# A change to a kernel

A Trainium2 kernel in Tile for eight cores. Each change is traced through the code before it is run; then its result is given, and at the end why.

## The inputs

From the reference program:

~~~python
D_MODEL = 1024
BATCH = 1
SEQ = 1024
DEPTH = 1
GRID_W = 64
Q_BLOCK = 128
ROPE_THETA = 10000.0
EPS = 1e-6
MLA_HEADS = 8
MLA_NOPE_DIM = 64
MLA_ROPE_DIM = 32
MLA_V_DIM = 64
Q_LORA_RANK = 256
KV_LORA_RANK = 128
GQA_HEADS = 8
GQA_KV_HEADS = 2
GQA_HEAD_DIM = 64
IN_COLS = (Q_LORA_RANK, KV_LORA_RANK, MLA_ROPE_DIM,
           GQA_HEADS * GQA_HEAD_DIM, GQA_KV_HEADS * GQA_HEAD_DIM, GQA_KV_HEADS * GQA_HEAD_DIM)
D_IN = sum(IN_COLS)
MLA_OUT = MLA_HEADS * MLA_V_DIM
GQA_OUT = GQA_HEADS * GQA_HEAD_DIM
D_MIX = MLA_OUT + GQA_OUT
D_FF = 2816
N_MOD = 9
kernel_name = "hybrid_mla_gqa_macaron_adaln_encoder"
_drawn_inputs = setup_float32
def setup_float32(seed: int = 0) -> dict:
    key = jax.random.key(0)
    ks = jax.random.split(key, 24)
    D, L = D_MODEL, DEPTH
    def w(k, shape, fan_in, mult=1.0):
        return jax.random.normal(k, shape, jnp.float32) * (fan_in ** -0.5) * mult
    def gain(k, shape):
        return 1.0 + 0.02 * jax.random.normal(k, shape, jnp.float32)
    return {
        "x": jax.random.normal(ks[0], (BATCH, SEQ, D), jnp.float32),
        "c": jax.random.normal(ks[1], (BATCH, D), jnp.float32),
        "w_ada": w(ks[2], (L, D, N_MOD * D), D, 0.5),
        "b_ada": 0.02 * jax.random.normal(ks[3], (L, N_MOD * D), jnp.float32),
        "g_ffn1": gain(ks[4], (L, D)),
        "w1_gu": w(ks[5], (L, D, 2 * D_FF), D),
        "w1_down": w(ks[6], (L, D_FF, D), D_FF),
        "g_mix": gain(ks[7], (L, D)),
        "w_in": w(ks[8], (L, D, D_IN), D),
        "g_q_lat": gain(ks[9], (L, Q_LORA_RANK)),
        "w_uq": w(ks[10], (L, Q_LORA_RANK, MLA_HEADS * (MLA_NOPE_DIM + MLA_ROPE_DIM)), Q_LORA_RANK),
        "g_kv_lat": gain(ks[11], (L, KV_LORA_RANK)),
        "w_ukv": w(ks[12], (L, KV_LORA_RANK, MLA_HEADS * (MLA_NOPE_DIM + MLA_V_DIM)), KV_LORA_RANK),
        "g_qhead": gain(ks[13], (L, GQA_HEAD_DIM)),
        "g_khead": gain(ks[14], (L, GQA_HEAD_DIM)),
        "g_out_mla": gain(ks[15], (L, MLA_OUT)),
        "g_out_gqa": gain(ks[16], (L, GQA_OUT)),
        "w_out": w(ks[17], (L, D_MIX, D), D_MIX),
        "g_ffn2": gain(ks[18], (L, D)),
        "w2_gu": w(ks[19], (L, D, 2 * D_FF), D),
        "w2_down": w(ks[20], (L, D_FF, D), D_FF),
        "g_final": gain(ks[21], (D,)),
    }
def setup_float32(seed=0):
    import zlib
    import numpy as np
    out = dict(_drawn_inputs(seed))
    spreads = {}
    factors = {'g_ffn1': 8.0,
     'g_mix': 8.0,
     'g_q_lat': 8.0,
     'g_kv_lat': 8.0,
     'g_qhead': 8.0,
     'g_khead': 8.0,
     'g_out_mla': 64.0,
     'g_out_gqa': 64.0,
     'g_ffn2': 22.379,
     'g_final': 7.561}
    for name, (base, spread) in spreads.items():
        noise = np.random.default_rng([zlib.crc32(name.encode()), seed]).standard_normal(out[name].shape)
        drawn = base * np.exp(spread * noise) if base else spread * noise
        out[name] = __import__('jax').numpy.asarray(drawn.astype(out[name].dtype))
    for name, factor in factors.items():
        out[name] = (out[name] * factor).astype(out[name].dtype)
    return out
def setup_inputs():
    return {k: jnp.asarray(v).astype(jnp.bfloat16) for k, v in setup_float32(0).items()}
~~~

## The kernel

This version passes the check below. Parts that the changes do not touch are left out, as marked.

~~~python
import numpy as np
import ml_dtypes
import concourse.bass as bass
import concourse.tile as tile
from concourse import mybir
from concourse.libnrt import PhysicalAddress, logical_to_physical_core_id, get_dma_mask_from_physical
BF = mybir.dt.bfloat16
F32 = mybir.dt.float32
HF = mybir.dt.float16
I32 = mybir.dt.int32
AF = mybir.ActivationFunctionType
ALU = mybir.AluOpType
# ... lines 13 to 42 left out
def kernel(tc, ins, outs):
    nc = tc.nc
    V, S, G, PE = nc.vector, nc.scalar, nc.gpsimd, nc.tensor
# ... lines 46 to 48 left out
    root = ExitStack()
    with root:
        root.enter_context(tc.manual_schedule(engines={POOL, mybir.EngineType.SP}))
        def pool(name, bufs=1, **kw):
            return root.enter_context(tc.sbuf_pool(name=name, bufs=bufs, **kw))
        per = pool("per")
        ring = pool("ring", bufs=11)
        def wtile(name):
            return ring.tile([128, 4096], BF, name=name, tag="w")
        ident = per.tile([128, 128], BF, name="ident")
        identh = per.tile([128, 128], HF, name="identh")
        identf = per.tile([128, 128], F32, name="identf")
        onesh = per.tile([128, 128], HF, name="onesh")
        onesb = per.tile([128, 1], BF, name="onesb")
        rows2 = per.tile([32, 128], BF, name="rows2")
        rows = per.tile([128, 128], BF, name="rows")
        vecT = per.tile([128, 107], F32, name="vecT")
        modT = per.tile([128, 72], F32, name="modT")
        gt1 = per.tile([128, 8], F32, name="gt1")
        gt2 = per.tile([128, 8], F32, name="gt2")
        Am = per.tile([128, 8], F32, name="Am")
        A2 = per.tile([128, 8], F32, name="A2")
        A1 = per.tile([128, 8], F32, name="A1")
        qgT = [per.tile([128, 4, 128], HF, name=f"qgT{q}") for q in range(2)]
        qmT = [per.tile([128, 4, 128], HF, name=f"qmT{q}") for q in range(2)]
        rope = per.tile([128, 192], F32, name="rope")
        gq = per.tile([128, 64], BF, name="gq")
        gk = per.tile([128, 64], BF, name="gk")
# ... lines 77 to 84 stand in the diff
        wsrc = per.tile([128, 512], BF, name="wsrc")
        w_uq = per.tile([128, 2, 768], BF, name="w_uq")
        w_uk = per.tile([128, 8, 128], BF, name="w_uk")
        w_ukv = per.tile([128, 8, 2, 64], BF, name="w_ukv")
        kT_m = per.tile([128, 8, 8, 128], HF, name="kT_m")
        v_m = per.tile([128, 8, 8, 65], BF, name="v_m")
        kT_g = per.tile([128, 8, 2, 128], HF, name="kT_g")
        v_g = per.tile([128, 8, 2, 65], BF, name="v_g")
        mg1 = per.tile([128, 8, 16], F32, name="mg1")
        mg2 = per.tile([128, 8, 24], F32, name="mg2")
# ... lines 95 to 114 stand in the diff
        early = early_cm.__enter__()
        cT = early.tile([128, 1], BF, name="cT")
        xT = early.tile([128, 8, 128], BF, name="xT")
        yrecv = early.tile([128, 8, 128], HF, name="yrecv")
        xp = early.tile([128, 1024], BF, name="xp")
        xo = early.tile([128, 1024], BF, name="xo")
        V.memset(wsrc[:], 0.0)
        warm_act = small.tile([128, 1], F32, name="warm_act")
        S.dma_start(out=cT[:], in_=ins["c"][0, :].unsqueeze(1))
        S.activation(warm_act[:], wsrc[:, 0:1], AF.Tanh)
        nc.sync.dma_start(out=wada[:, 0:2048], in_=ins["w_ada"][0, :, 0:2048])
        pid = nc.sync.partition_id()
        par = pid % 2
        nc.sync.dma_start(out=xo[:], in_=ins["x"][0, bass.ds(par * 128, 128), :])
        nc.sync.dma_start(out=xp[:], in_=ins["x"][0, bass.ds((1 - par) * 128, 128), :])
        def load_rows(eng, t, lo, n, ap):
            eng.dma_start(out=t[lo:lo + n, :], in_=ap.rearrange("(r p) -> r p", p=128))
        G.dma_start(out=ident[:], in_=ident_d[:, :])
        load_rows(G, rows, 0, 72, ins["b_ada"][0, :])
        load_rows(G, rows, 72, 8, ins["g_ffn1"][0, :])
# ... lines 135 to 137 left out
        def load_w1(lst, nm, base, i, gate=False):
            t = wtile(f"w1{nm}{i}")[:].rearrange("p (k f) -> p k f", k=8)[:, :, :g1w[i]]
            if gate:
                G.memset(t[0:1, 0, 0:1], 0.0)
            nc.sync.dma_start(out=t, in_=ins["w1_gu"][0, :, bass.ds(par * HALF + (base + g1o[i]), g1w[i])].rearrange("(k p) f -> p k f", p=128))
            lst.append(t)
        load_w1(wa1, "a", 0, 0)
        def loads_2():
            load_w1(wb1, "b", 2816, 0, True)
            for i in range(1, 4):
                load_w1(wa1, "a", 0, i)
                load_w1(wb1, "b", 2816, i)
                if i == 1:
                    nc.sync.dma_start(out=wada[:, 2048:5120], in_=ins["w_ada"][0, :, 2048:5120])
            load_rows(nc.sync, rows2, 0, 8, ins["g_mix"][0, :])
            load_rows(nc.sync, rows2, 8, 8, ins["g_ffn2"][0, :])
            load_rows(nc.sync, rows2, 16, 4, ins["g_out_mla"][0, :])
            load_rows(nc.sync, rows2, 20, 4, ins["g_out_gqa"][0, :])
            load_rows(nc.sync, rows2, 24, 2, ins["g_q_lat"][0, :])
            load_rows(nc.sync, rows2, 26, 1, ins["g_kv_lat"][0, :])
            for i in range(3):
                n = min(4, 11 - 4 * i)
                t = wtile(f"w1d{i}")[:].rearrange("p (k f) -> p k f", k=4)[:, :n, :]
                nc.sync.dma_start(out=t, in_=ins["w1_down"][0, i * 512:i * 512 + n * 128, :].rearrange("(k p) f -> p k f", p=128))
# ... lines 162 to 183 left out
        ps1 = ps1_cm.__enter__()
        def bank(p, dt=F32, name="bk"):
            return p.tile([128, 512] if dt == F32 else [128, 1024], dt, name=name, tag="bk")
# ... lines 187 to 195 left out
        def ada(lo, n, gath, stream, ps=None):
            ps = ps if ps is not None else bank(ps1)
# ... lines 198 to 205 left out
        def warm(n, ps=None):
            ps = ps if ps is not None else bank(ps1)
            for _ in range(n):
                PE.matmul(ps[:], lhsT=wsrc[:, 0:128], rhs=wsrc[:], start=True, stop=True)
# ... lines 210 to 252 left out
        def glu(ps, dst):
            th = tmp.tile([128, 256], F32, name="th", tag="th")
            u = tmp.tile([128, 256], F32, name="u", tag="u")
            S.activation(th[:], ps[:, 0:256], AF.Tanh, scale=0.5)
            V.scalar_tensor_tensor(u[:], th[:], 1.0, ps[:, 0:256], op0=ALU.add, op1=ALU.mult)
            V.scalar_tensor_tensor(dst, u[:], 1.0 / 32, ps[:, 256:512], op0=ALU.mult, op1=ALU.mult)
# ... lines 259 to 262 left out
        for i in range(4):
            if i == 0:
# ... lines 265 to 269 left out
                for cc_ in range(2):
                    glu(p2[cc_], act1[:, cc_, :])
                ch = 2
                continue
            for cc_ in range(3):
                ps = bank(ps1)
                up1(ps, wa1[i], 0, cc_)
                up1(ps, wb1[i], 256, cc_)
                glu(ps, act1[:, ch, :])
# ... lines 279 to 281 left out
        psv = bank(ps1, BF)
        PE.transpose(psv[:, :27], rows2[:27, :], ident[:27, :27])
        V.tensor_copy(vecT[:, 80:107], psv[:, :27])
        mods(16, 24, mg2)
        V.tensor_scalar(gt1[:], modT[:, 16:24], 8.0, None, op0=ALU.mult)
        V.scalar_tensor_tensor(Am[:], modT[:, 32:40], 1.0, vecT[:, 80:88], op0=ALU.add, op1=ALU.mult)
        shm, gtm, sh2 = modT[:, 24:32], modT[:, 40:48], modT[:, 48:56]
        for q in range(2):
            psx = bank(ps1, BF)
            for j in range(4):
                PE.transpose(psx[:, j * 128:(j + 1) * 128], xo[:, (q * 4 + j) * 128:(q * 4 + j + 1) * 128], ident[:])
            S.copy(xT[:, q * 4:q * 4 + 4, :], psx[:, :512].rearrange("p (j t) -> p j t", j=4))
        ysend = early.tile([128, 8, 128], HF, name="ysend")
        order = tc.manual_schedule(engines={mybir.EngineType.PE})
        order.__enter__()
        def down1(j, lo, ps, o, start, stop):
            for k in range(11):
                PE.matmul(ps[:, o:o + 128], lhsT=wd1[k // 4][:, k % 4, j * 128:(j + 1) * 128], rhs=act1[:, k, lo:lo + 128], start=(start and k == 0), stop=(stop and k == 10))
        for qs in ((0, 1), (2,), (3,)):
            pd = {q: bank(ps1) for q in qs}
            for ks in (range(9), (9, 10)):
                for q in qs:
                    for e in range(2):
                        for k in ks:
                            PE.matmul(pd[q][:, e * 128:e * 128 + 128], lhsT=wd1[k // 4][:, k % 4, (2 * q + e) * 128:(2 * q + e + 1) * 128], rhs=act1[:, k, 0:128],
                                      start=(e == 0 and k == 0), stop=(e == 1 and k == 10))
            for q in qs:
                (V.tensor_copy if q % 2 else S.copy)(ysend[:, 2 * q:2 * q + 2, :], pd[q][:, :256].rearrange("p (e t) -> p e t", e=2))
        with tc.collective(replica_groups=GROUPS, shared_outs=[yrecv[:]], sems=1, stream="y1") as cc:
            (s,) = cc.sems
            for arm in tc.SwitchCoreId([POOL], n=128):
                cc.remote_dma(yrecv[:], ysend[:], remote_sem=s, **_peer(arm, (arm.logical % 8) ^ 1))
            loads_3()
            cc.wait_inc(s, 16, acquire=[yrecv[:]])
# ... lines 316 to 350 stand in the diff
        def own1(j):
            b, o = slot[j]
            down1(j, 128, own[b], o, o == 0, False)
        def add1(b, js):
            n_ = 128 * len(js)
            PE.matmul(own[b][:, :n_], lhsT=identh[:], rhs=yrecv[:, js[0]:js[0] + len(js), :], start=False, stop=True)
# ... lines 357 to 362 stand in the diff
        add1(1, (2, 3))
        own1(4)
        own1(5)
        for j in range(4):
            n1.stat(j)
# ... lines 368 to 372 left out
        for j in (4, 5, 6):
            n1.stat(j)
        warm(2, wb1_)
        n1.stat(7)
        early_cm.__exit__(None, None, None)
        wa2, wb2, wd2 = [], [], []
        w2q = []
        for i in range(6):
            n = min(512, 2816 - 512 * i)
            for lst, base, nm in ((wa2, 0, "a"), (wb2, 2816, "b")):
                w2q.append((lst, f"w2{nm}{i}", n, ins["w2_gu"][0, :, base + i * 512:base + i * 512 + n].rearrange("(k p) f -> p k f", p=128)))
        def load_w2(n_tiles, gate=False):
            for _ in range(n_tiles):
                lst, nm, n, src = w2q.pop(0)
                t = wtile(nm)[:].rearrange("p (k f) -> p k f", k=8)[:, :, :n]
                if gate:
                    G.memset(t[0:1, 0, 0:1], 0.0)
                    gate = False
                nc.sync.dma_start(out=t, in_=src)
                lst.append(t)
        def loads_4():
# ... lines 394 to 400 stand in the diff
                t = wtile(f"w2d{i}")[:].rearrange("p (k f) -> p k f", k=4)[:, :n, :]
# ... lines 402 to 407 stand in the diff
        GSq = mid.tile([128, 64], HF, name="GSq")
        GCk = mid.tile([128, 64], F32, name="GCk")
        GSk = mid.tile([128, 64], F32, name="GSk")
        def halves(ap, w):
            return ap.rearrange("p (b s w) -> p b s w", b=2, s=2)
        def table(gc, gs, g):
            V.tensor_tensor(gc[:], rope[:, 0:64], g[:], op=ALU.mult)
            for s_ in range(2):
                V.tensor_tensor(halves(gs[:], 16)[:, :, s_, :], halves(rope[:, 64:128], 16)[:, :, s_, :], halves(g[:], 16)[:, :, 1 - s_, :], op=ALU.mult)
        vsg = mid.tile([128, 2, 65], BF, name="vsg")
        ksg = mid.tile([64, 2, 128], HF, name="ksg")
        vsm = mid.tile([128, 8, 65], BF, name="vsm")
        ksm = mid.tile([96, 8, 128], HF, name="ksm")
        kpe = mid.tile([128, 128], HF, name="kpe")
        mBg = mid.tile([128, 136], HF, name="mBg")
        mBm = mid.tile([128, 136], HF, name="mBm")
        qgn = mid.tile([128, 8, 64], HF, name="qgn")
        qmn = mid.tile([128, 800], HF, name="qmn")
        sj = mid.tile([128, 256], BF, name="sj")
        ada3 = []
        psa = bank(ps1)
# ... lines 429 to 435 stand in the diff
        G.memset(kpe[:], 0.0)
        G.memset(mBg[:], 0.0)
        G.memset(mBm[:], 0.0)
        G.memset(qmn[:, 768:800], 0.0)
        G.tensor_copy(w_uk[:, :, 0:64], w_ukv[:, :, 0, :])
        V.tensor_scalar(gq[:], gq[:], 0.125, None, op0=ALU.mult)
        table(GCq, GSq, gq)
        def rope_sum(E, t1, t2, src, H, D, C, Sn):
            w = D // 4
            E.tensor_tensor(t1, src, C.unsqueeze(1).to_broadcast([128, H, D]), op=ALU.mult)
            def v5(ap, s_):
                return ap.rearrange("p h (b s w) -> p h b s w", b=2, s=2)[:, :, :, s_, :]
            for s_ in range(2):
                sn = Sn.rearrange("p (b s w) -> p b s w", b=2, s=2)[:, :, s_, :].unsqueeze(1).to_broadcast([128, H, 2, w])
                E.tensor_tensor(v5(t2, s_), v5(src, 1 - s_), sn, op=ALU.mult)
            return t1, t2
        def f32t(nm, H, D, tag=None, dt=F32):
            if tag is not None:
                return mid.tile([128, H * D], dt, name=nm, tag=tag)[:].rearrange("p (h d) -> p h d", h=H)
            return mid.tile([128, H, D], dt, name=nm)[:]
        C32, S32 = rope[:, 128:160], rope[:, 160:192]
        ssk = mid.tile([128, 2], F32, name="ssk")
# ... lines 458 to 470 stand in the diff
        ksq = f32t("ksq", 2, 64, "pa")
        S.activation(ksq, kv3, AF.Square, scale=0.125)
        S.copy(zk2, kv3)
        S.copy(vsg[:, :, 0:64], pzk[:, 128:256].rearrange("p (h d) -> p h d", h=2))
        V.tensor_reduce(ssk[:], ksq, axis=AX.X, op=ALU.add)
        V.tensor_scalar(ssk[:], ssk[:], EPS, None, op0=ALU.add)
        rpow(rsk[:], ssk[:], 2)
        tk1, tk2 = rope_sum(V, f32t("tk1", 2, 64), f32t("tk2", 2, 64), zk2, 2, 64, GCk[:], GSk[:])
        V.tensor_tensor(tk1, tk1, tk2, op=ALU.add)
        kn = mid.tile([128, 2, 64], HF, name="kn")
# ... lines 481 to 491 stand in the diff
        ssl = mid.tile([128, 2], F32, name="ssl")
        rsl = mid.tile([128, 2], F32, name="rsl")
        q_copy(0)
        S.activation(sj[:, 0:128], pzl[:, 0:128], AF.Square, scale=128 ** -0.5, accum_out=ssl[:, 0:1])
        S.copy(zl2[:], pzl[:, 0:128])
        S.copy(zp2, pzl[:, 128:160].unsqueeze(1))
        t1, t2 = f32t("ta1", 8, 64, "ta1", HF), f32t("ta2", 8, 64, "ta2", HF)
        def q_stat(q):
            hh = slice(q * 4, q * 4 + 4)
            V.tensor_reduce(ssq[:, hh], qsq[q], axis=AX.X, op=ALU.add)
            V.tensor_scalar(ssq[:, hh], ssq[:, hh], EPS, None, op0=ALU.add)
        def q_rs(q):
            hh = slice(q * 4, q * 4 + 4)
            rpow(rsq[:, hh], ssq[:, hh], 4)
        def q_rot(q):
            hh = slice(q * 4, q * 4 + 4)
            rope_sum(V, t1[:, hh, :], t2[:, hh, :], zq2[:, hh, :], 4, 64, GCq[:], GSq[:])
            V.tensor_tensor(t1[:, hh, :], t1[:, hh, :], t2[:, hh, :], op=ALU.add)
# ... lines 510 to 522 stand in the diff
        kvT = mid.tile([128, 128], HF, name="kvT")
        qlT = mid.tile([128, 2, 128], HF, name="qlT")
        qflat = qgn[:].rearrange("p h d -> p (h d)")
        psts = [bank(ps1, HF)]
        def q_half(q):
            hh = slice(q * 4, q * 4 + 4)
            V.tensor_tensor(qgn[:, hh, :], t1[:, hh, :], rsq[:, hh].unsqueeze(2).to_broadcast([128, 4, 64]), op=ALU.mult)
            for h in range(4):
                o = (q * 4 + h) * 64
                w_ = 64 if h == 3 else 128
                PE.transpose(psts[q][:w_, h * 128:(h + 1) * 128], qflat[:, o:o + w_], identh[:])
        def q_evac(E, lo, n):
            q = lo // 4
            E(qgT[q][0:64, lo % 4:lo % 4 + n, :], psts[q][0:64, (lo % 4) * 128:(lo % 4 + n) * 128].rearrange("p (h t) -> p h t", h=n))
        gql = mid.tile([128, 2], F32, name="gql")
        S.activation(sj[:], pzu[:, :256], AF.Square, scale=1.0 / 16, accum_out=ssl[:, 1:2])
        S.copy(zu2[:], pzu[:, :256])
        G.tensor_scalar(ssl[:, 0:1], ssl[:, 0:1], EPS, None, op0=ALU.add)
        rpow(rsl[:, 0:1], ssl[:, 0:1], 1)
# ... lines 542 to 552 stand in the diff
        V.tensor_scalar(gql[:], vecT[:, 104:106], 96 ** -0.5, None, op0=ALU.mult)
        G.tensor_scalar(ssl[:, 1:2], ssl[:, 1:2], EPS, None, op0=ALU.add)
        rpow(rsl[:, 1:2], ssl[:, 1:2], 1)
        G.tensor_tensor(dgl[:, 1, :], identh[:], rsl[:, 1:2].to_broadcast([128, 128]), op=ALU.mult)
        ada3[0]()
        def lat_kv(pl):
            PE.matmul(pl[:, 0:128], lhsT=zl2[:], rhs=dgl[:, 0, :], start=True, stop=True)
            S.activation(kvT[:], pl[:, 0:128], AF.Copy, scale=vecT[:, 106:107])
# ... lines 561 to 567 stand in the diff
            for k in range(2):
                S.activation(qlT[:, k, :], pl[:, k * 128:128 + k * 128], AF.Copy, scale=gql[:, k:k + 1])
        ps1_cm.__exit__(None, None, None)
        osbs = [mid.tile([128, 512], HF, name=f"osb{g}", tag=f"ta{g + 1}") for g in (0, 1)]
        ssos = [mid.tile([128, 3], F32, name=f"sso{g}") for g in (0, 1)]
        with tc.sbuf_pool(name="ptp", bufs=3) as ptp, tc.psum_pool(name="pS", bufs=2, reuse_waits="tile") as pS, tc.psum_pool(name="pT", bufs=2, reuse_waits="tile") as pT, \
                tc.psum_pool(name="pO", bufs=1, reuse_waits="tile") as pO:
            def heads():
                for h in range(8):
                    kv = h // 4
                    yield dict(h=h, K=128, row=64, qT=qgT[h // 4][:, h % 4, :], mB=(mBg, mBm)[h % 2], kT=lambda lo, n, kv=kv: kT_g[:, lo:lo + n, kv, :],
                               v=lambda kt, kv=kv: v_g[:, kt, kv, :], scale=1.0, oc=4, gcol=100)
                for h in range(8):
                    yield dict(h=h, K=128, row=96, qT=qmT[h // 4][:, h % 4, :], mB=(mBg, mBm)[h % 2], kT=lambda lo, n, h=h: kT_m[:, lo:lo + n, h, :],
                               v=lambda kt, h=h: v_m[:, kt, h, :], scale=1.0, oc=0, gcol=96)
            def score_mm(d):
                h, K = d["h"], d["K"]
                ps = d["s"] = pS.tile([128, 1024], F32, name="s", tag="s")
                for q in range(2):
                    PE.matmul(ps[:, q * 512:(q + 1) * 512], lhsT=d["qT"][0:K, :], rhs=d["kT"](q * 4, 4), start=True, stop=True)
            def smax(d):
                V.tensor_reduce(d["mB"][:, d["row"] + d["h"]:d["row"] + d["h"] + 1], d["s"][:], axis=AX.X, op=ALU.max)
            def rowmax(d):
                pm = d["pm"] = pO.tile([128, 128], F32, name="pm", tag="pm")
                PE.matmul(pm[:], lhsT=d["mB"][:, d["h"]:d["h"] + 128], rhs=identh[:], start=True, stop=True)
            def rowcopy(d):
                row = d["row"]
                S.copy(d["qT"][row:row + 1, :], d["pm"][row:row + 1, :])
            def scoresT(d, q):
                if q == 0:
                    d["pt"] = ptp.tile([128, 8, 128], BF, name="pt", tag="pt")
                st = d["st"] = pT.tile([128, 4, 128], F32, name="st", tag="st")
                for i in range(4):
                    PE.matmul(st[:, i, :], lhsT=d["kT"](q * 4 + i, 1).rearrange("p o t -> p (o t)"), rhs=d["qT"][0:d["K"], :], start=True, stop=True)
            def expo(d, q):
                S.activation(d["pt"][:, q * 4:q * 4 + 4, :], d["st"][:], AF.Exp)
            state = {}
            def values(d):
                h = d["h"]
                if h % 4 == 0:
                    state["o"] = pO.tile([128, 4, 65], F32, name="o", tag="o")
                o = d["o"] = state["o"]
                for kt in range(8):
                    PE.matmul(o[:, h % 4, :], lhsT=d["pt"][:, kt, :], rhs=d["v"](kt), start=(kt == 0), stop=(kt == 7))
            def finish(d, lo, n, col):
# ... lines 613 to 645 left out
            def opm():
                return pO.tile([128, 4, 128], F32, name="ot", tag="pm")
            def transpose_q(q):
                pst = pO.tile([128, 1024], HF, name="qt", tag="pm")
# ... lines 650 to 666 left out
            def mla_q(q):
                psq = pO.tile([128, 512], F32, name="psq", tag="pm")
                for k in range(2):
                    PE.matmul(psq[:, :384], lhsT=qlT[:, k, :], rhs=w_uq[:, k, q * 384:(q + 1) * 384], start=(k == 0), stop=(k == 1))
                src = psq[:, :384].rearrange("p (h d) -> p h d", h=4)
                S.copy(qmv[:, q * 4:q * 4 + 4, 0:64], src[:, :, 0:64])
                V.tensor_copy(qp2[:, q * 4:q * 4 + 4, :], src[:, :, 64:96])
            def q_rope():
                tq1, tq2 = rope_sum(G, f32t("tq1", 8, 32, "pa"), f32t("tq2", 8, 32, "pb"), qp2, 8, 32, C32, S32)
                G.tensor_tensor(qmv[:, :, 64:96], tq1, tq2, op=ALU.add)
            def kvm_gather():
                allgather([(kT_m[0:96], ksm[:]), (v_m[:], vsm[:])], "kvm")
# ... lines 679 to 683 left out
            if True:
                accs = []
                wide = []
                def acc_tile(p, w, nm, tag):
                    t = p.tile([128, w], F32, name=nm, tag=tag)
                    wide.append(t)
                    accs.append(t[:, 0:256].rearrange("p (e t) -> p e t", e=2))
                def proj(b, ks, first):
                    for e in range(2):
                        j = 2 * b + e
                        for n_, k in enumerate(ks):
                            PE.matmul(accs[b][:, e, :], lhsT=w_out[:, k, j * 128:(j + 1) * 128], rhs=oT[:, k, :],
                                      start=(first and e == 0 and n_ == 0), stop=(not first and e == 1 and n_ == len(ks) - 1))
                lat_kv(pT.tile([128, 512], F32, name="pl", tag="st"))
                score_mm(hs[0])
                for t in range(n + 4):
# ... lines 700 to 708 left out
                        scoresT(pr, 0)
                        expo(pr, 0)
                        scoresT(pr, 1)
                    if 1 <= t <= n:
                        rowmax(hs[t - 1])
# ... lines 714 to 719 stand in the diff
                        score_mm(hs[t + 1])
                    if 0 <= t - 3 < n:
                        values(hs[t - 3])
                    if sqr:
# ... lines 724 to 727 left out
                    if t == 1:
# ... lines 729 to 731 left out
                        q_half1(pO.tile([128, 1024], HF, name="pq1", tag="pm"))
# ... lines 733 to 738 left out
                    if t in (6, 8):
                        transpose_q(t // 2 - 3)
                    if t == 9:
                        mods(40, 32, mg3)
# ... lines 743 to 748 stand in the diff
                        transpose_o(hs[7], (2 * t - 26, 2 * t - 25), (opm,))
                    if t in (n, n + 1):
                        acc_tile(pS, 1024, "acc", "s")
                        proj(t - n, (4, 5, 6, 7), True)
                    if t == n + 2:
                        for b in (2, 3):
                            acc_tile(pT, 512, "acct", "st")
                            proj(b, (4, 5, 6, 7), True)
# ... lines 757 to 788 stand in the diff
            else:
# ... lines 790 to 796 stand in the diff
        ofin = late.tile([128, 1024], BF, name="ofin")
        rsf = late.tile([128, 2], F32, name="rsf")
# ... lines 799 to 805 stand in the diff
            P = slice(h * 64, h * 64 + 64)
            if j == 7:
                V.tensor_reduce(sst[P], ssf[P, 0:3], axis=AX.X, op=ALU.add)
                V.tensor_scalar(sst[P], sst[P], EPS, None, op0=ALU.add)
            PE.transpose(px[:, e * 128:(e + 1) * 128], x3T[:, j, :], identf[:])
            if e:
                jk = late.tile([128, 256], BF, name="jk", tag="jk")
                S.activation(jk[P], px[P, :256], AF.Square, scale=1.0 / 32, accum_out=ssf[P, q:q + 1])
                V.tensor_tensor(ofin[P, q * 256:(q + 1) * 256], px[P, :256], gfin[P, q * 256:(q + 1) * 256], op=ALU.mult)
        def send(h):
            P = slice(h * 64, h * 64 + 64)
            G.tensor_tensor(sst[P], sst[P], ssf[P, 3:4], op=ALU.add)
            rpow(rsf[P, h:h + 1], sst[P], 1, P)
            V.tensor_scalar(ofin[P, 0:768], ofin[P, 0:768], rsf[P, h:h + 1], None, op0=ALU.mult)
            S.activation(ofin[P, 768:1024], ofin[P, 768:1024], AF.Copy, scale=rsf[P, h:h + 1])
            with tc.collective(replica_groups=GROUPS, shared_outs=[gat[:, h]], sems=1, stream=f"out{h}") as cc:
                for arm in tc.SwitchCoreId([POOL], n=128):
                    r = arm.logical % 8
                    D = slice((r % 2) * 64, (r % 2) * 64 + 64)
                    cc.remote_dma(gat[D, h, r // 2, :], ofin[P, :], remote_sem=cc.sems[0], **_peer(arm, 0))
                    if r == 0:
                        tot = 0
                        for p in range(8):
                            qp = logical_to_physical_core_id(arm.logical + p, arm.node_id_4)
                            tot += get_dma_mask_from_physical(qp, arm.pa.phys).bit_count()
                        cc.wait_inc(cc.sems[0], tot, acquire=[gat[:, h]])
        def store(h):
            for u in range(2):
                (nc.scalar if h and u else nc.sync).dma_start(out=ov[h, u], in_=gat[u * 64:u * 64 + 64, h])
        for h in range(2):
            T = slice(h * 64, h * 64 + 64)
# ... lines 837 to 864 stand in the diff
        send(1)
        store(1)
        order.__exit__(None, None, None)
~~~

## The check

Each version is built for the chip and then run in the instruction-level simulator with its race detector on. The run must end, and the outputs must be finite and agree with the reference within bounds. A version can fail by a data race, a semaphore race, a deadlock, NaN or inf, wrong values, a read of memory that it has not written, or a refusal by the build. The simulator fills memory that was never written with NaN and refuses most reads of bytes that still belong to an earlier tile. Tile gives a tile its slot at its first write; tiles of one tag take their slots in the order in which the code first writes them, while other ready work may be reordered; a deadlock over slots is found when the kernel is built.

## Change 1, to the kernel above

~~~diff
--- before.py
+++ after.py
@@ -77,8 +77,10 @@
         gfin = per.tile([128, 1024], BF, name="gfin")
         x1T = per.tile([128, 8, 128], F32, name="x1T")
         hT = per.tile([128, 8, 128], HF, name="hT")
+        Rs = per.tile([128, 128], HF, name="Rs")
         oT = per.tile([128, 8, 128], HF, name="oT")
         x2T = per.tile([128, 8, 128], F32, name="x2T")
+        act2a = per.tile([128, 4, 128], HF, name="act2a")
         w_reg = per.tile([128, 9216], BF, name="w_reg")
         wada = w_reg[:, :9216]
         w_out = w_reg[:, :8192].rearrange("p (k f) -> p k f", k=8)
@@ -95,20 +97,20 @@
         mg3 = per.tile([128, 8, 32], F32, name="mg3")
         small = pool("small", bufs=2)
         tmp = pool("tmp", bufs=3)
-        sq = pool("sq", bufs=4)
+        sq = pool("sq", bufs=8)
         hneg = per.tile([128, 8], F32, name="hneg")
         V.memset(hneg[:], -0.5)
         def rpow(out, v, n, part=slice(None)):
             G.tensor_tensor(out, v, hneg[part, :n], op=ALU.pow)
-        def allgather(pairs, stream, between=None):
+        def allgather(pairs, stream, pre=None):
             dsts = [d for d, _ in pairs]
             with tc.collective(replica_groups=GROUPS, shared_outs=dsts, sems=len(pairs), stream=stream) as cc:
+                if pre is not None:
+                    pre()
                 incs = []
                 for s, (dst, src) in zip(cc.sems, pairs):
                     pat = "R p f -> S p R f" if len(src.shape) == 2 else "R p a f -> S p R a f"
                     incs.append(cc.remote_dma_broadcast_einops(dst, src, remote_sem=s, repeat=pat))
-                if between is not None:
-                    between()
                 for s, inc, dst in zip(cc.sems, incs, dsts):
                     cc.wait_inc(s, inc, acquire=[dst])
         early_cm = tc.sbuf_pool(name="early", bufs=1)
@@ -316,35 +318,39 @@
         order2 = tc.manual_schedule(engines={mybir.EngineType.Activation, mybir.EngineType.DVE})
         order2.__enter__()
         class NormT:
-            def __init__(self, ss, xs, A, sh, dst):
-                self.ss, self.xs, self.A, self.sh, self.dst = ss, xs, A, sh, dst
+            def __init__(self, ss, xs, A, sh, xa, dst):
+                self.ss, self.xs, self.A, self.sh, self.xa, self.dst = ss, xs, A, sh, xa, dst
                 self.t = {}
             def square(self, j):
                 t = self.t[j] = sq.tile([128, 128], BF, name="sqt", tag="sqt")
                 S.activation(t[:], self.xs[:, j, :], AF.Square, scale=1.0 / 32)
+            def scale(self, j, E):
+                if E is S:
+                    S.activation(self.xa[:, j, 0:128], self.xs[:, j, :], AF.Copy, scale=self.A[:, j:j + 1])
+                else:
+                    E.tensor_scalar(self.xa[:, j, 0:128], self.xs[:, j, :], self.A[:, j:j + 1], None, op0=ALU.mult)
             def stat(self, j):
                 PE.matmul(self.ss[:, 0:1], lhsT=self.t[j][:], rhs=onesb[:], start=(j == 0), stop=(j == 7))
-            def rstd(self, R, wb, between=None, nw=4):
+            def rstd(self, between=None):
                 vs = small.tile([128, 2], F32, name="vs", tag="vs")
                 V.tensor_scalar(vs[:, 0:1], self.ss[:, 0:1], EPS, None, op0=ALU.add)
                 rpow(vs[:, 1:2], vs[:, 0:1], 1)
                 if between is not None:
                     between()
-                dg = sq.tile([128, 128], HF, name="dg", tag="dg")
-                V.tensor_scalar(dg[:], identh[:], vs[:, 1:2], None, op0=ALU.mult)
-                self.R = R
-                warm(nw, wb)
-                PE.matmul(self.R[:, :128], lhsT=onesh[:], rhs=dg[:], start=True, stop=True)
-                warm(2, wb)
+                self.dg = small.tile([128, 128], HF, name="dg", tag="dg")
+                V.tensor_scalar(self.dg[:], identh[:], vs[:, 1:2], None, op0=ALU.mult)
+            def spread(self, R):
+                PE.matmul(R[:, :128], lhsT=onesh[:], rhs=self.dg[:], start=True, stop=True)
+                V.tensor_copy(Rs[:], R[:, :128])
             def apply(self):
-                for j in range(8):
-                    t = sq.tile([128, 128], F32, name="hv", tag="hv")
-                    V.scalar_tensor_tensor(t[:], self.xs[:, j, :], self.A[:, j:j + 1], self.R[:, :128], op0=ALU.mult, op1=ALU.mult)
-                    if j % 3 == 2:
-                        G.tensor_scalar(self.dst[:, j, :], t[:], self.sh[:, j:j + 1], None, op0=ALU.add)
-                    else:
-                        S.activation(self.dst[:, j, :], t[:], AF.Identity, bias=self.sh[:, j:j + 1])
-        n1 = NormT(bank(ps1, name="ss"), x1T, Am, shm, hT)
+                for lo, n_ in ((0, 2), (2, 3), (5, 3)):
+                    V.tensor_tensor(self.dst[:, lo:lo + n_, :], self.xa[:, lo:lo + n_, 0:128], Rs[:].unsqueeze(1).to_broadcast([128, n_, 128]), op=ALU.mult)
+                    for j in range(lo, lo + n_):
+                        if j % 2:
+                            V.tensor_scalar(self.dst[:, j, :], self.dst[:, j, :], self.sh[:, j:j + 1], None, op0=ALU.add)
+                        else:
+                            S.activation(self.dst[:, j, :], self.dst[:, j, :], AF.Identity, bias=self.sh[:, j:j + 1])
+        n1 = NormT(bank(ps1, name="ss"), x1T, Am, shm, oT, hT)
         wb1_ = bank(ps1, name="wb")
         own = [bank(ps1, name="own") for _ in range(5)]
         slot = {0: (0, 0), 1: (0, 128), 2: (1, 0), 3: (1, 128), 4: (2, 0), 5: (2, 128), 6: (3, 0), 7: (4, 0)}
@@ -357,6 +363,7 @@
             for j in js:
                 V.scalar_tensor_tensor(x1T[:, j, :], own[b][:, slot[j][1]:slot[j][1] + 128], gt1[:, j:j + 1], xT[:, j, :], op0=ALU.mult, op1=ALU.add)
                 n1.square(j)
+                n1.scale(j, S)
         for j in range(4):
             own1(j)
         add1(0, (0, 1))
@@ -394,7 +401,6 @@
             G.memset(w_out[0:1, 0, 0:1], 0.0)
             nc.sync.dma_start(out=w_out, in_=ins["w_out"][0].rearrange("(k p) f -> p k f", p=128))
             load_w2(1)
-            nc.sync.dma_start(out=gfin[:], in_=ins["g_final"][:].unsqueeze(0).to_broadcast([128, 1024]))
             load_w2(len(w2q))
             for i in range(6):
                 n = min(4, 22 - 4 * i)
@@ -402,6 +408,7 @@
                 nc.sync.dma_start(out=t, in_=ins["w2_down"][0, i * 512:i * 512 + n * 128, :].rearrange("(k p) f -> p k f", p=128))
                 wd2.append(t)
         load_w2(1)
+        nc.sync.dma_start(out=gfin[:], in_=ins["g_final"][:].unsqueeze(0).to_broadcast([128, 1024]))
         mid_cm = tc.sbuf_pool(name="mid", bufs=1, reuse_waits="tile")
         mid = mid_cm.__enter__()
         GCq = mid.tile([128, 64], HF, name="GCq")
@@ -429,7 +436,10 @@
         def n1_between():
             table(GCk, GSk, gk)
             ada3.append(ada(40, 32, mg3, "mod3", psa))
-        n1.rstd(bank(ps1, name="R"), wb1_, n1_between, nw=2)
+        n1.rstd(n1_between)
+        warm(2, wb1_)
+        n1.spread(bank(ps1, name="R"))
+        warm(2, wb1_)
         n1.apply()
         G.memset(vsg[:, :, 64:65], 1.0)
         G.memset(vsm[:, :, 64:65], 1.0)
@@ -458,13 +468,13 @@
         rsk = mid.tile([128, 2], F32, name="rsk")
         ssq = mid.tile([128, 8], F32, name="ssq")
         rsq = mid.tile([128, 8], F32, name="rsq")
-        pzk, pzq, pzl, pzu = bank(ps1), bank(ps1), bank(ps1), bank(ps1)
+        pzk, pzq, pzl, pzu, pzr = [bank(ps1) for _ in range(5)]
         def zmm(*cols):
             for k in range(8):
                 for ps, lo, n in cols:
                     PE.matmul(ps[:, :n], lhsT=hT[:, k, :], rhs=w_in[k][:, lo:lo + n], start=(k == 0), stop=(k == 7))
         zmm((pzk, 928, 256))
-        zmm((pzq[:, 0:256], 416, 256))
+        zmm((pzq, 416, 256))
         zmm((pzl, 256, 160))
         kv3 = pzk[:, 0:128].rearrange("p (h d) -> p h d", h=2)
         zk2 = f32t("zk2", 2, 64)
@@ -481,11 +491,11 @@
         V.tensor_tensor(kn[:], tk1, rsk[:].unsqueeze(2).to_broadcast([128, 2, 64]), op=ALU.mult)
         zq2 = f32t("zq2", 8, 64, dt=HF)
         qsq = [f32t(f"qsq{q}", 4, 64, t_) for q, t_ in ((0, "pb"), (1, "pa"))]
-        qv3 = pzq[:].rearrange("p (h d) -> p h d", h=8)
+        qv3 = [t_[:, 0:256].rearrange("p (h d) -> p h d", h=4) for t_ in (pzq, pzr)]
         def q_copy(q):
             hh = slice(q * 4, q * 4 + 4)
-            S.activation(qsq[q], qv3[:, hh, :], AF.Square, scale=0.125)
-            S.copy(zq2[:, hh, :], qv3[:, hh, :])
+            S.activation(qsq[q], qv3[q], AF.Square, scale=0.125)
+            S.copy(zq2[:, hh, :], qv3[q])
         zl2 = mid.tile([128, 128], HF, name="zl2")
         zu2 = mid.tile([128, 256], HF, name="zu2")
         zp2 = f32t("zp2", 1, 32)
@@ -510,13 +520,12 @@
         q_stat(0)
         pst = bank(ps1, HF)
         PE.transpose(pst[:, :128], kn[:].rearrange("p h d -> p (h d)"), identh[:])
-        zmm((pzq[:, 256:512], 672, 256))
+        zmm((pzr[:, 0:256], 672, 256))
         zmm((pzu, 0, 256))
+        V.tensor_copy(ksg[:, 0, :], pst[0:64, :128])
         V.tensor_copy(ksg[:, 1, :], pst[64:128, :128])
-        S.copy(ksg[:, 0, :], pst[0:64, :128])
-        allgather([(kT_g[0:64], ksg[:]), (v_g[:], vsg[:])], "kvg")
+        allgather([(kT_g[0:64], ksg[:]), (v_g[:], vsg[:])], "kvg", lambda: q_rs(0))
         load_w2(1, True)
-        q_rs(0)
         q_rot(0)
         q_copy(1)
         dgl = mid.tile([128, 2, 128], HF, name="dgl")
@@ -542,11 +551,8 @@
         q_half(0)
         q_stat(1)
         q_rs(1)
-        wq_ = bank(ps1)
-        warm(2, wq_)
         V.tensor_scalar(dgl[:, 0, :], identh[:], rsl[:, 0:1], None, op0=ALU.mult)
-        q_evac(V.tensor_copy, 2, 2)
-        q_evac(S.copy, 0, 2)
+        q_evac(V.tensor_copy, 0, 4)
         tp1, tp2 = rope_sum(G, f32t("tp1", 1, 32), f32t("tp2", 1, 32), zp2, 1, 32, C32, S32)
         G.tensor_tensor(kpe[:, 64:96].unsqueeze(1), tp1, tp2, op=ALU.add)
         q_rot(1)
@@ -561,7 +567,6 @@
         def q_half1(ps):
             psts.append(ps)
             q_half(1)
-            q_evac(V.tensor_copy, 4, 4)
         def lat_q(pl):
             for k in range(2):
                 PE.matmul(pl[:, k * 128:128 + k * 128], lhsT=zu2[:, k * 128:(k + 1) * 128], rhs=dgl[:, 1, :], start=True, stop=True)
@@ -714,6 +719,8 @@
                         rowcopy(hs[t - 1])
                     if t < n:
                         smax(hs[t])
+                    if t == 2:
+                        q_evac(V.tensor_copy, 4, 4)
                     if pr:
                         expo(pr, 1)
                     if t + 1 < n:
@@ -743,6 +750,8 @@
                     if t == 10:
                         V.tensor_scalar(gt2[:], modT[:, 64:72], 8.0, None, op0=ALU.mult)
                         V.scalar_tensor_tensor(A2[:], modT[:, 56:64], 1.0, vecT[:, 88:96], op0=ALU.add, op1=ALU.mult)
+                        xa = kT_g[:].rearrange("p r h t -> p r (h t)")
+                        V.tensor_copy(xa[:, :, 128:129], sh2.unsqueeze(2))
                     if t == 11:
                         norm_o(hs[7], G)
                     if t in (13, 14):
@@ -757,32 +766,74 @@
                 norm_o(hs[15], V)
                 warm(3, wide[1][:, 512:1024])
                 transpose_o(hs[15], (0, 1, 2, 3), (lambda: pO.tile([128, 4, 128], F32, name="ot1", tag="pm"), lambda: pO.tile([128, 2, 128], F32, name="ot2", tag="o")))
-                ss2 = wide[0][:, 512:1024]
-                n2 = NormT(ss2, x2T, A2, sh2, hT)
+                n2 = NormT(pO.tile([128, 512], F32, name="ss2", tag="pm"), x2T, A2, sh2, xa, hT)
                 for b in range(4):
                     proj(b, (0, 1, 2, 3), False)
                     for e in range(2):
                         j = 2 * b + e
                         V.scalar_tensor_tensor(x2T[:, j, :], accs[b][:, e, :], gtm[:, j:j + 1], x1T[:, j, :], op0=ALU.mult, op1=ALU.add)
                         n2.square(j)
+                        if j in (1, 3, 4):
+                            n2.scale({1: 0, 3: 1, 4: 2}[j], S)
+                for j in range(4, 8):
+                    n2.scale(j, V)
+                n2.scale(3, S)
+                def raw(c2, u, k):
+                    for b, wl in enumerate((wa2, wb2)):
+                        for e in range(2):
+                            c = c2 * 2 + e
+                            o = b * 512 + e * 129
+                            PE.matmul(u[:, o:o + 129], lhsT=wl[c // 4][:, k, (c % 4) * 128:(c % 4 + 1) * 128], rhs=xa[:, k, 0:129],
+                                      start=(k == 0 and e == 0), stop=(k == 7 and e == 1))
+                def glu_raw(c2, u):
+                    uv = u[:].rearrange("p (b w) -> p b w", b=2)[:, :, 0:258].rearrange("p b (e w) -> p b e w", e=2)
+                    bb = small.tile([128, 4], F32, name="bb", tag="bb")
+                    hb = small.tile([128, 4], F32, name="hb", tag="hb")
+                    V.tensor_copy(bb[:].rearrange("p (b e) -> p b e", b=2), uv[:, :, :, 128])
+                    V.tensor_scalar(hb[:, 0:2], bb[:, 0:2], 0.5, None, op0=ALU.mult)
+                    V.tensor_scalar(hb[:, 2:4], bb[:, 0:2], 1.0 / 32, None, op0=ALU.mult)
+                    tt = ptp.tile([128, 4, 128], F32, name=f"tt{c2}", tag="pt")
+                    for b in range(2):
+                        V.tensor_tensor(tt[:, 2 * b:2 * b + 2, :], uv[:, b, :, 0:128], Rs[:].unsqueeze(1).to_broadcast([128, 2, 128]), op=ALU.mult)
+                    th = tmp.tile([128, 256], F32, name="th", tag="th")
+                    ga = mid.tile([128, 256], F32, name=f"ga{c2}")
+                    gu = tmp.tile([128, 256], F32, name="u", tag="u")
+                    for e in range(2):
+                        f = slice(e * 128, e * 128 + 128)
+                        S.activation(th[:, f], tt[:, e, :], AF.Tanh, scale=0.5, bias=hb[:, e:e + 1])
+                        S.activation(ga[:, f], tt[:, e, :], AF.Identity, scale=1.0 / 32, bias=hb[:, 2 + e:3 + e])
+                    V.scalar_tensor_tensor(gu[:], th[:], 1.0, ga[:], op0=ALU.add, op1=ALU.mult)
+                    for e in range(2):
+                        V.scalar_tensor_tensor(act2a[:, 2 * c2 + e, :], tt[:, 2 + e, :], bb[:, 2 + e:3 + e], gu[:, e * 128:e * 128 + 128], op0=ALU.add, op1=ALU.mult)
+                u0 = pS.tile([128, 1024], F32, name="u0", tag="s")
+                for k in range(4):
+                    raw(0, u0, k)
                 for j in range(6):
                     n2.stat(j)
-                wb2_ = pO.tile([128, 512], F32, name="wb2", tag="pm")
-                warm(3, wb2_)
+                for k in range(4, 8):
+                    raw(0, u0, k)
                 for j in range(6, 8):
                     n2.stat(j)
-                n2.rstd(pO.tile([128, 128], F32, name="R2", tag="o"), wb2_, nw=6)
+                n2.rstd()
+                u1 = pS.tile([128, 1024], F32, name="u1", tag="s")
+                for k in range(8):
+                    if k == 3:
+                        n2.spread(pO.tile([128, 128], F32, name="R2", tag="o"))
+                    raw(1, u1, k)
                 n2.apply()
+                glu_raw(0, u0)
+                glu_raw(1, u1)
         order2.__exit__(None, None, None)
-        ps2 = root.enter_context(tc.psum_pool(name="ps2", bufs=8, reuse_waits="tile"))
+        psA = root.enter_context(tc.psum_pool(name="psA", bufs=4, reuse_waits="tile"))
+        psB = root.enter_context(tc.psum_pool(name="psB", bufs=4, reuse_waits="tile"))
         mid_cm.__exit__(None, None, None)
         late = root.enter_context(tc.sbuf_pool(name="late", bufs=1, reuse_waits="tile"))
-        act2 = late.tile([128, 22, 128], HF, name="act2")
-        for c2 in range(11):
-            ps = bank(ps2)
+        act2 = late.tile([128, 18, 128], HF, name="act2")
+        for c2 in range(2, 11):
+            ps = bank(psA if 6 <= c2 < 10 else psB)
             quad = [(wl[(c2 * 2 + e) // 4][:, :, ((c2 * 2 + e) % 4) * 128:((c2 * 2 + e) % 4 + 1) * 128], o + e * 128)
                     for wl, o in ((wa2, 0), (wb2, 256)) for e in range(2)]
-            if c2 == 0:
+            if c2 == 2:
                 for k in range(8):
                     for n_, (wt, o) in enumerate(quad):
                         PE.matmul(ps[:, o:o + 128], lhsT=wt[:, k, :], rhs=hT[:, k, :], start=(k == 0 and n_ == 0), stop=(k == 7 and n_ == 3))
@@ -790,7 +841,7 @@
                 for wt, o in quad:
                     for k in range(8):
                         PE.matmul(ps[:, o:o + 128], lhsT=wt[:, k, :], rhs=hT[:, k, :], start=(k == 0), stop=(k == 7))
-            glu(ps, act2[:, 2 * c2:2 * c2 + 2, :].rearrange("p a t -> p (a t)"))
+            glu(ps, act2[:, 2 * c2 - 4:2 * c2 - 2, :].rearrange("p a t -> p (a t)"))
         x3T = late.tile([128, 8, 128], F32, name="x3T")
         ssf = late.tile([128, 4], F32, name="ssf")
         sst = late.tile([128, 1], F32, name="sst")
@@ -799,7 +850,7 @@
         G.memset(x3T[:], 0.0)
         gat = kT_m[:].bitcast(BF).rearrange("p (h s) a t -> p h s (a t)", h=2)
         ov = outs[0][0, :, :].rearrange("(s u h t) f -> h u t s f", s=4, u=2, h=2)
-        pxs = [bank(ps2, name="px") for _ in range(4)]
+        pxs = [bank(psA, name="px") for _ in range(4)]
         def out_piece(h, j):
             q, e = j // 2, j % 2
             px = pxs[q]
@@ -837,28 +888,31 @@
             pend = {}
             def downs(j, ks):
                 if j not in pend:
-                    pend[j] = bank(ps2)
+                    pend[j] = bank(psB)
                 for k in ks:
-                    PE.matmul(pend[j][:, :64], lhsT=wd2[k // 4][:, k % 4, j * 128:(j + 1) * 128], rhs=act2[:, k, T], start=(k == 0), stop=(k == 21))
-            for j in range(8):
-                if h == 0 and j == 0:
-                    downs(0, range(20))
-                    downs(1, range(20))
-                    downs(0, (20, 21))
-                else:
-                    lo = 20 if h == 0 and j == 1 else 0
-                    downs(j, range(lo, 14))
-                    if h or j > 1:
-                        if h == 0 and j == 2:
-                            out_piece(0, 0)
-                        if j:
-                            out_piece(h, j - 1)
-                        else:
-                            out_piece(0, 7)
-                            send(0)
-                    downs(j, range(max(lo, 14), 22))
-                ps = pend[j]
-                V.scalar_tensor_tensor(x3T[:, j, T], ps[:, :64], gt2[:, j:j + 1], x2T[:, j, T], op0=ALU.mult, op1=ALU.add)
+                    PE.matmul(pend[j][:, :64], lhsT=wd2[k // 4][:, k % 4, j * 128:(j + 1) * 128], rhs=(act2a[:, k, T] if k < 4 else act2[:, k - 4, T]), start=(k == 0), stop=(k == 21))
+            def close(j):
+                V.scalar_tensor_tensor(x3T[:, j, T], pend[j][:, :64], gt2[:, j:j + 1], x2T[:, j, T], op0=ALU.mult, op1=ALU.add)
+            if h == 0:
+                for ks in (range(16), range(16, 20), range(20, 22)):
+                    for j in range(4):
+                        downs(j, ks)
+                        if ks[0] == 20:
+                            close(j)
+                todo = {4: (0, 1), 5: (2, 3), 6: (4, 5), 7: (6,)}
+                lo = 4
+            else:
+                todo = {j: (j - 1,) for j in range(1, 8)}
+                lo = 0
+            for j in range(lo, 8):
+                downs(j, range(14))
+                if j == 0:
+                    out_piece(0, 7)
+                    send(0)
+                for i in todo.get(j, ()):
+                    out_piece(h, i)
+                downs(j, range(14, 22))
+                close(j)
                 if h and j == 6:
                     store(0)
         out_piece(1, 7)
~~~

### Trace

1. Hunks in order.
 - Tiles: `Rs` (256 B) and `act2a` (1024 B) join `per`.
 - `sq` goes from 4 to 8 buffers. `allgather` trades `between` for `pre`, run before the broadcasts.
 - `NormT` gains `xa`, `scale` and `spread`. `dg` moves to `small`, and tags `dg` and `hv` leave `sq`.
 - n1 scales into `oT`. The `gfin` load moves earlier on SP. `n1.rstd` and `spread` are split.
 - `pzr` is a new bank, `qv3` a list, and `ksg` is evacuated by V only. `q_rs(0)` goes into the collective. `wq_` goes, and `q_evac(0, 4)` is one copy.
 - `q_evac(4, 4)` moves to `t == 2`.
 - `kT_g` becomes `xa` at `t == 10`, with `sh2` in column 128.
 - The tail adds `raw` and `glu_raw` (u0, u1 in tag `s`; `ss2` in `pm`; R2 in `o`; `tt` in `pt`; `ga` in `mid`).
 - `ps2` splits into `psA` and `psB`. `act2` shrinks to 18, and the downs are reordered.

2. `sq` and the n2 order. Does any ring jam? S runs square 0, 1, scale 0, square 2, 3, scale 1, square 4, scale 2, squares 5 to 7, scale 3. PE runs `raw(0, u0, 0..3)` before `n2.stat(0)`. `raw` at k=3 needs scale 3, which stands behind square 7. With 4 buffers square 4 would need stat 0, a cycle. The line `sq = pool("sq", bufs=8)` holds all eight. Square 0 of n2 needs only n1's stat 0, which is long past.

3. Coverage of `xa`. S writes 0, 1, 2 and 3; `for j in range(4, 8): n2.scale(j, V)` writes the others. Column 128 of all eight rows comes from `V.tensor_copy(xa[:, :, 128:129], sh2.unsqueeze(2))`. All of 0:129 is written before `raw`. `sh2` is modT 48:56, filled by `mods(40, 32, mg3)` at t=9.

4. Is `kT_g` still needed at t=10? GQA heads are 0 to 7. `score_mm(hs[t + 1])` reads it last at t=6. The printed part does not show `pr`'s definition, but `values(hs[t - 3])` consumes head 7 at t=10 and its `pt` must be made by then. With `pr` at t-2, the last `scoresT` read of `kT_g` is at t=9. Heads 8 onward take `kT_m`. Tile orders the write behind earlier reads, and the remote writes were acquired in the kvg collective.

5. PSUM flags in `raw`. For b=0, columns 0:129 and 129:258; for b=1, 512:641 and 641:770. Each half is one 2 KiB bank, and no output crosses a bank. `start` is set only at k=0, e=0. The Trainium skill's PSUM page states that this clears the bits of the whole bank, so e=1 at k=0 finds clear bits and overwrites, then accumulates. No second start comes in that bank while the group is open. The stats that interrupt u0 go to `ss2` in `pm`, another bank.

6. Slots in the tail. `wide[0]` and `wide[1]` fill both `s` slots. u0 takes a slot when V has read `accs[0]`, u1 when `accs[1]` is read; both precede on V. `ss2` is first written at stat 0, after `ot1` in `pm`. R2 follows `ot2` in `o`. None of these releases waits on a later PE instruction.

7. `glu_raw` by value. Column 128 gives bias Wᵀsh2 per output row, unscaled by Rs, which is right. `bb` is (gate e0, e1, up e0, e1). Tanh takes 0.5·tt + 0.5·bb, and `ga` is (tt + bb)/32. `gu` = (th+1)·ga, and the product uses `tt[:, 2 + e]` with `bb[:, 2 + e]`. This equals `glu` on normalised input. Each tensor_tensor has a single PSUM input. `tt` is 4·128·4 = 2048 B, the same as `pt`.

8. Does fp16 overflow in `xa`? x2 has a spread of some tens, since the 64-fold gains are multiplied by a gate of about 0.5 or less. A2 is about 22 times (1+scale). Peaks come to around 10^4, below 65504. Rs is near 0.03, a normal fp16 number. The accumulation is fp32, so the added roundings are of order 5e-4.

9. `q_evac(4, 4)` at t=2. Does the `pm` slot jam? pq1 is filled under `if t == 1:`, although lines 729 to 731 are left out. At t=2 PE reaches `rowmax(hs[1])`, which wants the slot held by pq1 until V's evacuation. V has `smax(hs[2])` first. That needs `score_mm(hs[2])`, issued on PE at t=1 ahead of `q_half1`. It writes mBg, last read by rowmax(hs[0]) at t=1. So V proceeds, evacuates, and rowmax follows. The copy precedes head 4's `score_mm` at t=3. Lines 733 to 738 are left out, and a further `pm` tile there cannot be judged.

10. ps1 banks. `psa`, pzk, pzq, pzl, pst, pzr, pzu and psts[0] are eight even if none were freed. R is released by the Rs copy, and `wb1_` after its last warm. The pool's size is in a left-out part, but pzq, pzl and pzk are drained by S before q_half(0).

11. `pre` in the collective. `q_rs(0)` on G waits for `q_stat(0)` on V, then S's q_copy(0), then pzq. None of them needs the gather. `q_stat(0)` stands before the allgather. Both `ksg` copies are on V from the same `pst`.

12. n1. `Am` is computed on V before `add`'s scaling. `apply` reads the `oT` that `scale` wrote in full, and the pieces 0:2, 2:5 and 5:8 cover eight rows. The in-place shifts use identical patterns. `oT`'s later writes by the heads are tracked.

13. FFN2 tail. c2=2 writes act2 0:2 and c2=10 writes 16:18. `downs` uses act2a for k<4, else k-4 up to 17. At h=0 four pend tiles fill `psB`; the fourth may wait for c2=10's glu, which needs no later PE work. j=4 waits on `close(0)`, traced before. Pieces: j=4 sends 0, 1; j=5 2, 3; j=6 4, 5; j=7 6; then h=1 does (0, 7) and `send(0)`. Every piece follows its close. `pxs` follow c2 6 to 9 in `psA`, which their glus free.

14. Space. `per` grows by 1280, `small` by about 600 and `mid` by 2048, while `sq` shrinks by 2048: net about 1.9 KiB at the peak with `mid` open. The total cannot be formed, since act1 and other tiles are in left-out lines. The printed tiles suggest a tight fit, so a refusal stays possible.

15. Weighing. No certain fault is found. Left are the unseen space total and the unseen `pm` users near t=1. The riskiest new access is the reuse of `kT_g` as `xa`, closed by heads 8 onward taking `kT=lambda lo, n, h=h: kT_m[:, lo:lo + n, h, :]`. The forecast is a pass.

Verdict before the run: it passes the check (chance of passing: 77 in 100).

### Result

The version passed the check.

## Why change 1 passed

A near version deadlocked:

~~~text
concourse.bass_interp.DeadlockException: Deadlock detected!
Tile sqt_1956 (needed by I-1957, InstActivation from kernel.py::326) is waiting for a slot of tag 'sqt' (without tag= or offset=, a tile's tag is its name) of pool 'sq' (bufs=4); all of that tag's slots are held by sqt_1926, sqt_1929, sqt_1941, sqt_1944.
Tile w2b5_1326 (needed by I-1327, InstDMACopy from kernel.py::398) is waiting for a slot of tag 'w' of pool 'ring' (bufs=11); all of that tag's slots are held by w2a0_1008, w2a1_1308, w2a2_1312, w2a3_1316, w2a4_1320, w2a5_1324, w2b0_1194, w2b1_1310, w2b2_1314, w2b3_1318, w2b4_1322.
[cut]
~~~

From that version to this one:

~~~diff
--- before.py
+++ after.py
@@ -98,5 +98,5 @@
         small = pool("small", bufs=2)
         tmp = pool("tmp", bufs=3)
-        sq = pool("sq", bufs=4)
+        sq = pool("sq", bufs=8)
         hneg = per.tile([128, 8], F32, name="hneg")
         V.memset(hneg[:], -0.5)
~~~

The easiest place to break was the S and PE order around n2. On S, `n2.square(j)` for j = 0 to 4 runs before `scale` 2, which comes straight after square 4; `scale` 3 comes after square 7. On PE, `raw(0, u0, k)` for k = 0 to 3 runs before `n2.stat(0)`, the first reader that frees a `sqt` slot. `raw` at k = 2 reads row 2 of `xa`, so it waits for `scale` 2.

With four slots, square 4 needs a slot that only stat 0 frees. Stat 0 stands on PE behind `raw` at k = 2, which waits for `scale` 2, and that stands behind square 4 on S: a cycle. `sq = pool("sq", bufs=8)` holds all eight squares, so S reaches the scales without any stat of n2.

The message fits: `bufs=4`, four `sqt` tiles holding, and I-1957 asking for a fifth. Counting the instructions between the printed tile numbers, with eight `proj` matmuls per pair, makes it square 4. The w2b5 wait is likely a consequence: the last reads of w2a0 and w2b0 are those of `raw(1, u1, k)`, which stand behind the cycle, so no `w` slot is freed.

The rule comes from the code's fixed engine orders plus the stated slot rule, and the message confirms it. Tile found the near version's deadlock while building, so no program reached a chip.

The trace in hindsight. Step 2 decided it: it derived the cycle of the near version and closed it with `bufs=8`. It named scale 3, "which stands behind square 7"; that is true, but `raw` at k = 2 blocks earlier, on scale 2 behind square 4. 

Step 15 ranked the `kT_g` reuse as riskiest, although the ring of step 2 was the place one line from failure.

Step 4 inferred `pr` from left-out lines; steps 9, 10 and 14 rested on left-out `pm` users, the pool size and the space total; step 8 guessed magnitudes. The pass settles the space doubt, the `pm` doubt and, for these inputs, the value range, in the build and simulator only.

To carry over. When new matmuls are put ahead of the reads that free a ring, and both engines keep a fixed order, list each engine's order and count how many ring tiles must be live before the first freeing read can run. Compare that count with `bufs`.
